# A change to a kernel

A Trainium2 kernel in Tile for eight cores. Each change is traced through the code before it is run; then its result is given, and at the end why.

## The inputs

From the reference program:

~~~python
D_MODEL = 4096
BATCH = 1
SEQ = 256
DEPTH = 1
MEM_LEN = 256
HEAD_DIM = 128
DIL_GROUPS = ((128, 1), (512, 4), (2048, 16))
ATTN_WIDTH = 3 * D_MODEL // 8
CONV_WIDTH = 3 * D_MODEL // 8
XATTN_WIDTH = D_MODEL // 4
MIX_WIDTH = ATTN_WIDTH + CONV_WIDTH + XATTN_WIDTH
N_ATTN_HEADS = ATTN_WIDTH // HEAD_DIM
HEADS_PER_DIL = N_ATTN_HEADS // len(DIL_GROUPS)
N_XATTN_HEADS = 4
XATTN_HEAD_DIM = XATTN_WIDTH // N_XATTN_HEADS
CONV_K = 3
IN_COLS = 4 * ATTN_WIDTH + 4 * CONV_WIDTH + 2 * XATTN_WIDTH
BLOCK = 128
ROPE_THETA = 10000.0
EPS = 1e-6
NEG_INF = -1e30
kernel_name = "hybrid_dilated_conv_memory_layer"
_drawn_inputs = setup_float32
def setup_float32(seed: int = 0) -> dict:
    key = jax.random.key(0)
    ks = jax.random.split(key, 10)
    f32 = jnp.float32
    x = jax.random.normal(ks[0], (BATCH, SEQ, D_MODEL), f32)
    mem = jax.random.normal(ks[1], (BATCH, MEM_LEN, D_MODEL), f32)
    pre_norm = 1.0 + 0.05 * jax.random.normal(ks[2], (DEPTH, D_MODEL), f32)
    w_in = jax.random.normal(ks[3], (DEPTH, D_MODEL, IN_COLS), f32) * D_MODEL ** -0.5
    conv_w = jax.random.normal(ks[4], (DEPTH, CONV_K, CONV_WIDTH), f32) * CONV_K ** -0.5
    mem_norm = 1.0 + 0.05 * jax.random.normal(ks[5], (DEPTH, D_MODEL), f32)
    w_mem_kv = jax.random.normal(ks[6], (DEPTH, D_MODEL, 2 * XATTN_WIDTH), f32) * D_MODEL ** -0.5
    w_out = jax.random.normal(ks[7], (DEPTH, MIX_WIDTH, D_MODEL), f32) * MIX_WIDTH ** -0.5
    post_norm = 1.0 + 0.05 * jax.random.normal(ks[8], (DEPTH, D_MODEL), f32)
    return {"x": x, "mem": mem, "pre_norm": pre_norm, "w_in": w_in, "conv_w": conv_w,
            "mem_norm": mem_norm, "w_mem_kv": w_mem_kv, "w_out": w_out,
            "post_norm": post_norm}
def setup_float32(seed=0):
    import zlib
    import numpy as np
    out = dict(_drawn_inputs(seed))
    spreads = {}
    factors = {'mem_norm': 8.0}
    for name, (base, spread) in spreads.items():
        noise = np.random.default_rng([zlib.crc32(name.encode()), seed]).standard_normal(out[name].shape)
        drawn = base * np.exp(spread * noise) if base else spread * noise
        out[name] = __import__('jax').numpy.asarray(drawn.astype(out[name].dtype))
    for name, factor in factors.items():
        out[name] = (out[name] * factor).astype(out[name].dtype)
    return out
def setup_inputs():
    return {k: jnp.asarray(v).astype(jnp.bfloat16) for k, v in setup_float32(0).items()}
~~~

## The kernel

This version passes the check below. Parts that the changes do not touch are left out, as marked.

~~~python
from contextlib import ExitStack
import ml_dtypes
import numpy as np
import concourse.bass as bass
from concourse import mybir
from concourse.libnrt import (
    PhysicalAddress,
    get_dma_mask_from_physical,
    logical_to_physical_core_id,
)
BF = mybir.dt.bfloat16
F32 = mybir.dt.float32
F16 = mybir.dt.float16
ALU = mybir.AluOpType
ACTF = mybir.ActivationFunctionType
AX = mybir.AxisListType
POOL = mybir.EngineType.Pool
EPS = 1e-6
D = 4096
S = 256
DEPTH_A = 5
DEPTH_B = 4
DEPTH_C = 3
KT = 32
def input_shard_spec():
    chip = ("core_a", "core_b", "hbm")
    return {
        "w_out": (None, None, chip),
        "post_norm": (None, chip),
        "mem": (None, None, chip),
        "mem_norm": (None, chip),
        "w_mem_kv": (None, chip, None),
    }
def _rope_tables():
    def cs(half, pos):
        inv = 1.0 / (10000.0 ** (np.arange(half, dtype=np.float64) / half))
        ang = inv[:, None] * np.asarray(pos, np.float64)[None, :]
        return np.cos(ang), np.sin(ang)
# ... lines 39 to 44 left out
    one, zero = np.ones((128, S)), np.zeros((128, S))
# ... lines 46 to 52 left out
def _masks():
    out = np.zeros((2, 128, 3, S), np.float32)
    j = np.arange(S)[None, :]
    for h in range(2):
        i = np.arange(128)[:, None] + 128 * h
        for g, dil in enumerate((1, 4, 16)):
            d = i - j
            ok = (d >= 0) & (d % dil == 0) & (d // dil <= 128)
            out[h, :, g, :] = np.where(ok, 0.0, -1e30)
    return out.reshape(2, 128, 3 * S)
def _arm_targets(arm, n=4):
    node = arm.node_id_4
    r = arm.logical % 8
    chip = arm.logical - r
    got = {}
    for q in range(n):
        ph = logical_to_physical_core_id(chip + r - r % n + q, node, trn_type="TRN2")
        got[q] = (
            PhysicalAddress.from_phys(ph),
            get_dma_mask_from_physical(int(arm) % 128, ph),
        )
    return r, got
def _split_engines(masks, counts):
    taken, got = 0, []
    for mask, n in zip(masks, counts):
        free = [e for e in range(16) if mask >> e & 1 and not taken >> e & 1][:n]
        assert len(free) == n, (masks, counts)
        m = sum(1 << e for e in free)
        taken |= m
        got.append(m)
    return got
def kernel(tc, ins, outs):
# ... lines 85 to 91 left out
    pre = ins["pre_norm"]
# ... lines 93 to 99 left out
    identf_d = nc.inline_tensor(ident_np, name="ident_f")
    ident_d = nc.inline_tensor(ident_np.astype(ml_dtypes.bfloat16), name="ident_b")
    sel_np = np.zeros((2, 128, 2), np.float32)
    sel_np[0, :, 0] = 1.0
    sel_np[1, :, 0] = 0.5
    sel_np[1, :, 1] = 0.5
    sel_d = nc.inline_tensor(sel_np, name="sel_tab")
    def core_idx(eng):
        pid = eng.partition_id()
        return eng.snap(pid // 2), eng.snap(pid // 4), eng.snap(pid % 4), eng.snap(pid % 2)
    with ExitStack() as es:
        consts = es.enter_context(tc.sbuf_pool(name="consts", bufs=1))
        wpool = es.enter_context(tc.sbuf_pool(name="wts", bufs=10))
        big = es.enter_context(tc.sbuf_pool(name="big", bufs=1))
        work = es.enter_context(tc.sbuf_pool(name="work", bufs=2))
        one = es.enter_context(tc.sbuf_pool(name="one", bufs=1))
        psum = es.enter_context(tc.psum_pool(name="ps", bufs=6))
        psum_t = es.enter_context(tc.psum_pool(name="pst", bufs=2))
        can1 = one.tile([128, 2816], BF, name="can1")
        can2 = one.tile([128, 2, 2, 2, 128], BF, name="can2")
        yAall = one.tile([128, 8, 5, 128], BF, name="yAall")
        can3 = one.tile([128, 2, 258], BF, name="can3")
        can4 = one.tile([128, 258], BF, name="can4")
        yTall = one.tile([128, 8, 2, 128], BF, name="yTall")
        yHall = one.tile([128, 8, 128], BF, name="yHall")
        mall = big.tile([128, 8, 516], BF, name="mall", tag="f0")
        mmsg = big.tile([128, 8, 516], BF, name="mmsg", tag="f1")
        ces = ExitStack()
        cc = ces.enter_context(
            tc.collective(
                replica_groups=groups,
                shared_outs=[t[:] for t in (can1, can2, can3, can4, yAall, yTall, yHall, mall)],
                sems=8,
            )
        )
        gam = consts.tile([32, 128], BF, name="gam")
        gmm = consts.tile([4, 128], BF, name="gmm")
        ident = consts.tile([128, 128], BF, name="ident")
        nc.scalar.dma_start(out=gmm[:], in_=memn[0].rearrange("(j p) -> j p", p=128))
        nc.scalar.dma_start(out=ident[:], in_=ident_d[:, :])
        nc.scalar.dma_start(out=gam[:], in_=pre[0].rearrange("(j p) -> j p", p=128))
        eps = consts.tile([128, 1], F32, name="eps")
        nc.gpsimd.memset(eps[:], EPS)
        j_s, s_s, m_s, h_s = core_idx(nc.sync)
        j_p, s_p, m_p, h_p = core_idx(nc.gpsimd)
        mhalf = consts.tile([128, 2], F32, name="mhalf")
        nc.gpsimd.memset(mhalf[:], -0.5)
        gcv = consts.tile([16, 128], BF, name="gcv")
        nc.vector.memset(gcv[:], 0.0)
        for t in range(3):
            nc.gpsimd.dma_start(
                out=gcv[5 * t : 5 * t + 3, :], in_=conv_w[:, bass.ds(j_p * 384 + t * 128, 128)]
            )
        sel = consts.tile([128, 2], F32, name="sel")
# ... lines 154 to 156 left out
        xn = [big.tile([128, D], BF, name="xn%d" % t) for t in range(2)]
        mn = one.tile([128, 2, 512], BF, name="mn", tag="mn")
        loads = []
        def load(dst, src, depth):
            ins_ = nc.sync.dma_start(out=dst, in_=src)
            if len(loads) >= 10:
                tc.add_manual_dep(
                    ins_.ins, loads[-depth].ins.name,
                    mybir.DependencyInfo(mybir.DependencyClass.Sync, mybir.DependencyReason.DATA),
                    reason="bounded queue",
                )
            loads.append(ins_)
        m_v = mem.rearrange("(t p) d -> p t d", p=128)
        wa = w_in[:, 0:6144].rearrange("(kt p) (m g s c) -> p kt m g s c", p=128, m=4, g=3, s=2)
        wx = w_in[:, 12288:14336].rearrange("(kt p) (q s b c) -> p kt q s b c", p=128, q=2, s=2, b=2)
        wm = w_mkv.rearrange("(kt p) c -> p kt c", p=128)
        wc = w_in[:, 6144:12288].rearrange("(kt p) (s c) -> p kt s c", p=128, s=4)
        wo = w_out.rearrange("(kt p) c -> p kt c", p=128)
        mq_s = nc.sync.snap(m_s // 2)
        identf = consts.tile([128, 128], F32, name="identf")
        tab = consts.tile([128, 6, S], F32, name="rope")
        tab16 = consts.tile([128, 6, S], F16, name="rope16")
        mask = consts.tile([128, 3 * S], BF, name="mask")
        gpost = consts.tile([128, 512], BF, name="gpost")
        def load_x(c):
            for t in range(2):
                load(
                    xn[t][:, c * 512 : (c + 1) * 512],
                    x[t * 128 : (t + 1) * 128, c * 512 : (c + 1) * 512],
                    DEPTH_A,
                )
        load(mn[:], m_v, DEPTH_A)
        w2 = []
        for c in range(2):
            w = wpool.tile([128, 4, 1024], BF, name="w")
            for e in range(4):
                load(
                    w[:, :, e * 256 : (e + 1) * 256],
                    wm[:, :, c * 1024 + e * 256 : c * 1024 + (e + 1) * 256], DEPTH_A)
            w2.append(w)
            if c == 0:
                load_x(0)
        w1 = []
        for c in range(8):
            w = wpool.tile([128, 4, 1024], BF, name="w")
            ks = slice(4 * c, 4 * c + 4)
            for g in range(3):
                load(
                    w[:, :, g * 256 : (g + 1) * 256],
                    wa[:, ks, bass.ds(m_s, 1), g, bass.ds(s_s, 1), :].rearrange(
                        "p k o i d -> p k (o i d)"
                    ), DEPTH_A)
                if g == (1 if c == 0 else 0) and c < 7:
                    load_x(c + 1)
            load(
                w[:, :, 768:1024],
                wx[
                    :, ks, bass.ds(mq_s, 1), bass.ds(s_s, 1), bass.ds(h_s, 1), :
                ].rearrange("p k o i b d -> p k (o i b d)"), DEPTH_A)
            w1.append(w)
            if c == 2:
                load(identf[:], identf_d[:, :], DEPTH_A)
                load(
                    tab16[:, 4:6],
                    rope_d[bass.ds(m_s, 1), 4:6].rearrange("o t p s -> p (o t) s"),
                    DEPTH_A,
                )
            if c == 5:
                load(
                    tab16[:, 0:4],
                    rope_d[bass.ds(m_s, 1), 0:4].rearrange("o t p s -> p (o t) s"),
# ... lines 228 to 233 left out
        while k0 < KT:
            n = min(5, KT - k0)
            w = wpool.tile([128, n, 2, 384], BF, name="w")
# ... lines 237 to 257 left out
        for pair in rows:
            w = wpool.tile([128, 8, 512], BF, name="w")
            for e in range(4):
                load(
                    w[:, 2 * e : 2 * e + 2],
                    pair[e // 2][:, 2 * (e % 2) : 2 * (e % 2) + 2, :],
                    DEPTH_C,
                )
            w5.append(w)
        wz = consts.tile([128, 256], BF, name="wz")
        nc.vector.memset(wz[:], 0.0)
        wps = psum_t.tile([128, 256], F32, name="tp")
        for n in range(17):
            nc.tensor.matmul(wps[:], lhsT=wz[:, 0:128], rhs=wz[:], start=True, stop=True)
        def per_partition(src, n, nm):
            ps = psum_t.tile([128, n], BF, name="tp")
            nc.tensor.transpose(ps[:], src[:], ident[0:n, 0:n])
            dst = consts.tile([128, n], F32, name=nm)
            nc.vector.tensor_copy(dst[:], ps[:])
            return dst
        gmT = per_partition(gmm, 4, "gmT")
        xT = big.tile([128, KT, S], BF, name="xT")
        def transpose_in(src, c0, dst, g, split=False):
            tp = psum_t.tile([128, 4, S], BF, name="tp")
            for k in range(4):
                for t in range(2):
                    col = c0 + k * 128
                    nc.tensor.transpose(
                        tp[:, k, t * 128 : (t + 1) * 128], src(t)[:, col : col + 128], ident[:]
                    )
            if split:
                for k in range(4):
                    nc.vector.tensor_scalar(
                        dst[:, k], tp[:, k], g[:, k : k + 1], None, op0=ALU.mult
                    )
                return
            nc.vector.tensor_tensor(
                out=dst, in0=tp[:], in1=g.unsqueeze(2).to_broadcast([128, 4, S]), op=ALU.mult
            )
        pe_order = ExitStack()
        pe_order.enter_context(tc.manual_schedule(engines={mybir.EngineType.PE, mybir.EngineType.Activation, mybir.EngineType.DVE}))
        def x_in(c):
            transpose_in(lambda t: xn[t], c * 512, xT[:, 4 * c : 4 * c + 4, :], gT[:, 4 * c : 4 * c + 4])
        def rstd(ss, nm):
            v = one.tile([128, 2], F32, name=nm + "v")
            nc.vector.tensor_scalar(v[:], ss[:], 1.0 / D, EPS, op0=ALU.mult, op1=ALU.add)
            nc.gpsimd.tensor_tensor(out=v[:], in0=v[:], in1=mhalf[:], op=ALU.pow)
            rb = one.tile([128, 2, 128], F32, name=nm + "rb", tag="rb")
            nc.vector.tensor_copy(rb[:], v[:].unsqueeze(2).to_broadcast([128, 2, 128]))
            return rb
        def on_all(rb, nm):
            bps = psum_t.tile([128, S], F32, name="tp")
            for t in range(2):
                nc.tensor.matmul(
                    bps[:, t * 128 : (t + 1) * 128], lhsT=rb[:, t], rhs=identf[:],
                    start=True, stop=True,
                )
            rbc = one.tile([128, S], F32, name=nm + "rbc")
            nc.vector.tensor_copy(rbc[:], bps[:])
            return rbc
        xsp = one.tile([128, 2, 8], F32, name="xsp")
        def x_sq(c):
            for t in range(2):
                junk = one.tile([128, 1024], BF, name="junk", tag="ctz")
                nc.scalar.activation(
                    junk[:, 0:512], xn[t][:, c * 512 : (c + 1) * 512], ACTF.Square,
                    accum_out=xsp[:, t, c : c + 1],
                )
        def th(ap):
            return ap.rearrange("p (t s) -> p t s", t=2)
        def rope_pair(a0, a1, cos, sin, outs_):
            for o, (p, q, op) in enumerate(((a0, a1, ALU.subtract), (a1, a0, ALU.add))):
                t1 = work.tile([128, 2, S], F32, name="t1")
                t2 = work.tile([128, 2, S], F32, name="t2")
                nc.vector.tensor_tensor(out=t1[:, 0], in0=p, in1=cos, op=ALU.mult)
                nc.vector.tensor_tensor(out=t2[:, 0], in0=q, in1=sin, op=ALU.mult)
                nc.vector.tensor_tensor(out=outs_[o], in0=th(t1[:, 0]), in1=th(t2[:, 0]), op=op)
        def group_exchange(dst_tile, moves, recv):
            for arm in tc.SwitchCoreId([POOL], n=256):
                r, tgt = _arm_targets(arm)
                lst = moves(r % 4)
                ms = _split_engines([tgt[q][1] for q, *_ in lst], [n for *_, n in lst])
                cc.remote_dma_fused(
                    [
                        bass.RemoteDMATransfer(
                            dma_engine_mask=m,
                            srcs=[s_],
                            dsts=[
                                bass.Dst(
                                    d_, rid=tgt[q][0].rid, pnc=tgt[q][0].pnc, write_sem=recv.sem
                                )
                            ],
                            alu_op=bass.HOSTGEN_ALU_COPY,
                        )
                        for (q, d_, s_, _), m in zip(lst, ms)
                    ]
                )
            cc.wait_inc(recv, 16, acquire=[dst_tile[:]])
        def f2(ap):
            return ap.rearrange("p a b -> p (a b)")
        def f3(ap):
            return ap.rearrange("p a b c -> p (a b c)")
        mT = one.tile([128, 4, S], BF, name="mT", tag="mR")
        transpose_in(lambda t: mn[:, t], 0, mT[:], gmT[:], True)
        for n in range(3):
            nc.tensor.matmul(wps[:], lhsT=wz[:, 0:128], rhs=wz[:], start=True, stop=True)
        gT = per_partition(gam, 32, "gT")
        for j in range(8):
            ps = psum.tile([128, 2, S], F32, name="acc")
# ... lines 367 to 381 left out
        ms = one.tile([128, 2], F32, name="ms")
        for t in range(2):
            junk = one.tile([128, 1024], BF, name="junk", tag="ctz")
            nc.scalar.activation(
                junk[:, 0:512], mn[:, t, :], ACTF.Square, accum_out=ms[:, t : t + 1]
            )
        msb = ms[:].unsqueeze(1).to_broadcast([128, 8, 2])
        nc.vector.tensor_copy(mmsg[:, :, 512:514], msb)
        nc.vector.tensor_tensor(
            out=mmsg[:, :, 514:516], in0=msb, in1=mmsg[:, :, 512:514], op=ALU.subtract
        )
        inc = cc.remote_dma_broadcast_einops(
            mall[:], mmsg[:], remote_sem=cc.sems[0], rearrange="R p S f -> S p R f"
        )
        cc.wait_inc(cc.sems[0], inc, acquire=[mall[:]])
        msum = one.tile([128, 2, S], F32, name="msum", tag="sc")
        mem_rows = {}
        def mem_sum(u):
            nc.vector.tensor_reduce(
                msum[:, u, :],
                mall[:, :, u * S : (u + 1) * S].rearrange("p r s -> p s r"),
                axis=AX.X,
                op=ALU.add,
            )
        def mem_rms():
            mss = one.tile([128, 2], F32, name="mss")
            nc.vector.tensor_reduce(
                mss[:],
                mall[:, :, 512:516].rearrange("p r (a t) -> p t r a", t=2),
                axis=AX.XY,
                op=ALU.add,
            )
            return rstd(mss, "m")
        def mem_tab(rb):
            rm = on_all(rb, "m")
            for q in range(4, 6):
                nc.gpsimd.tensor_tensor(out=tab[:, q, :], in0=tab16[:, q, :], in1=rm[:], op=ALU.mult)
        def mem_rope():
            mM = one.tile([128, 2, 2, 128], BF, name="mM", tag="mn")
            rope_pair(
                msum[:, 0, :], msum[:, 1, :], tab[:, 4, :], tab[:, 5, :],
                [mM[:, :, 0, :], mM[:, :, 1, :]],
            )
            def moves2(m):
                d_ = f3(can2[:, 1 - m // 2])
                return [(2 * (m % 2) + h, d_, f3(mM[:]), 8) for h in range(2)]
            group_exchange(can2, moves2, cc.sems[2])
        acc1 = [psum.tile([128, 2, S], F32, name="acc") for _ in range(4)]
        x_sq(0)
        for c in range(8):
            if 0 < c < 7:
                x_in(c + 1)
            if c < 7:
                x_sq(c + 1)
            if c == 3:
                rbm = mem_rms()
                mem_sum(0)
            if c == 4:
                mem_tab(rbm)
                mem_sum(1)
            if c == 5:
                mem_rope()
            if c == 6:
                xss = one.tile([128, 2], F32, name="xss")
                nc.vector.tensor_reduce(xss[:], xsp[:], axis=AX.X, op=ALU.add)
                rbx = rstd(xss, "x")
            if c == 7:
                rx = on_all(rbx, "x")
                for q in range(4):
                    nc.gpsimd.tensor_tensor(
                        out=tab[:, q, :], in0=tab16[:, q, :], in1=rx[:], op=ALU.mult
                    )
            steps = [(k, u) for k in range(4) for u in range(8)]
            if c in (0, 7):
                steps = [(k, 2 * v + e) for v in range(4) for k in range(4) for e in range(2)]
            for n_, (k, u) in enumerate(steps):
                if c == 0 and n_ == 8:
                    x_in(1)
                kk = 4 * c + k
                nc.tensor.matmul(
                    acc1[u // 2][:, u % 2, :],
                    lhsT=w1[c][:, k, u * 128 : (u + 1) * 128],
                    rhs=xT[:, kk, :],
                    start=(kk == 0 and u % 2 == 0),
                    stop=(kk == KT - 1),
                    skip_group_check=True,
                )
        fin = [big.tile([128, 8, 516], BF, name="fin%d" % t, tag="f%d" % t) for t in range(2)]
        for f in fin:
            nc.gpsimd.memset(f[:].bitcast(mybir.dt.uint32), 0)
        mR = one.tile([128, 2, 2, 3, 128], BF, name="mR", tag="mR")
        mX = one.tile([128, 2, 2, 128], BF, name="mX")
        def acc(u):
            return acc1[u // 2][:, u % 2, :]
        for g in range(3):
            t1 = work.tile([128, 2, S], F32, name="t1")
            t2 = work.tile([128, 2, S], F32, name="t2")
            def tb(q, lo, hi):
                return tab[lo:hi, q, :].unsqueeze(1).to_broadcast([hi - lo, 2, S])
# ... lines 481 to 496 left out
        def moves1(m):
            lst = []
            for q in range(4):
                a, h = divmod(q, 2)
                if m in (1, 2):
                    lst.append((q, cK if m == 1 else cV, f3(mR[:, a]), 3))
                else:
                    lst.append((q, cQ if m == 0 else cZ, f2(mR[:, a, h]), 3))
            for h in range(2):
                lst.append((2 * (m % 2) + h, cQX if m < 2 else cZX, f2(mX[:, h]), 2))
            return lst
        group_exchange(can1, moves1, cc.sems[1])
        yA = one.tile([128, 5, 128], BF, name="yA")
        def softmax(sc_ap, n, scale, nm):
            nmx = one.tile([128, 1], F32, name=nm + "nmx")
# ... lines 512 to 514 left out
            p = one.tile([128, n], BF, name=nm + "p")
            ssum = one.tile([128, 1], F32, name=nm + "sum")
# ... lines 517 to 519 left out
            rs = one.tile([128, 1], F32, name=nm + "rs")
            nc.vector.reciprocal(rs[:], ssum[:])
            dg = one.tile([128, 128], BF, name=nm + "dg", tag=nm + "dg")
# ... lines 523 to 525 left out
        def self_scores():
# ... lines 527 to 529 left out
            sc = one.tile([128, 3, S], F32, name="sc", tag="sc")
            sps0 = psum.tile([128, 2, S], F32, name="acc")
            sps1 = psum.tile([128, 2, S], F32, name="acc")
# ... lines 533 to 546 left out
            vps = psum_t.tile([128, 6, 128], BF, name="tp")
            for t in range(2):
                for g in range(3):
                    nc.tensor.transpose(vps[:, t * 3 + g, :], v4[:, t, g, :], ident[:])
            vt = one.tile([128, 6, 128], BF, name="vt")
            nc.vector.tensor_copy(vt[:], vps[:])
            att.update(p=p, dg=dg, vt=vt)
        def self_probs():
            p, dg = att["p"], att["dg"]
            pT = one.tile([128, 6, 128], BF, name="pT")
            for half in range(2):
                pps = psum.tile([128, 3, 128], F32, name="acc")
                for b in range(3):
                    blk = half * 3 + b
                    nc.tensor.matmul(
                        pps[:, b, :], lhsT=p[:, blk * 128 : (blk + 1) * 128], rhs=dg[:],
                        start=True, stop=True, skip_group_check=True,
                    )
                nc.scalar.copy(pT[:, half * 3 : half * 3 + 3, :], pps[:])
            zz = one.tile([128, 5, 128], F32, name="zz")
            zcat = can1[:, 1920:2304].rearrange("p (g s) -> p g s", g=3)
            nc.scalar.activation(zz[:, 0:3, :], zcat, ACTF.Tanh, scale=0.5)
            zxc = cZX.rearrange("p (g s) -> p g s", g=2)
            nc.scalar.activation(zz[:, 3:5, :], zxc, ACTF.Tanh, scale=0.5)
            nc.vector.scalar_tensor_tensor(
                out=zz[:, 0:3, :], in0=zz[:, 0:3, :], scalar=1.0, in1=zcat, op0=ALU.add, op1=ALU.mult
            )
            nc.vector.scalar_tensor_tensor(
                out=zz[:, 3:5, :], in0=zz[:, 3:5, :], scalar=1.0, in1=zxc, op0=ALU.add, op1=ALU.mult
            )
            att.update(pT=pT, zz=zz)
        def self_out():
            vt, pT, zz = att["vt"], att["pT"], att["zz"]
            ops = psum.tile([128, 3, 128], F32, name="acc")
# ... lines 581 to 590 left out
        def mem_scores():
# ... lines 592 to 594 left out
            xps = psum.tile([128, S], F32, name="acc")
            for t in range(2):
                for u in range(2):
                    nc.tensor.matmul(
                        xps[:, t * 128 : (t + 1) * 128], lhsT=qx[:, u, :], rhs=mk[:, t, u, :],
                        start=(u == 0), stop=(u == 1), skip_group_check=True,
                    )
            px, dgx = softmax(xps[:], S, 256.0**-0.5, "x")
            mvps = psum_t.tile([128, 4, 128], BF, name="tp")
            for t in range(2):
                for u in range(2):
                    nc.tensor.transpose(mvps[:, t * 2 + u, :], mv[:, t, u, :], ident[:])
            mvt = one.tile([128, 4, 128], BF, name="mvt")
            nc.vector.tensor_copy(mvt[:], mvps[:])
            att.update(px=px, dgx=dgx, mvt=mvt)
        def mem_probs():
            px, dgx = att["px"], att["dgx"]
            pxps = psum.tile([128, 2, 128], F32, name="acc")
            for t in range(2):
                nc.tensor.matmul(
                    pxps[:, t, :], lhsT=px[:, t * 128 : (t + 1) * 128], rhs=dgx[:],
                    start=True, stop=True, skip_group_check=True,
                )
            pxT = one.tile([128, 2, 128], BF, name="pxT")
            nc.scalar.copy(pxT[:], pxps[:])
            att.update(pxT=pxT)
        def mem_out():
            mvt, pxT, zz = att["mvt"], att["pxT"], att["zz"]
            oxps = psum.tile([128, 2, 128], F32, name="acc")
# ... lines 624 to 635 left out
            )
            cc.wait_inc(cc.sems[3], inc, acquire=[yAall[:]])
        def conv_half(a0, a1, n, nm):
            rb_ = rx[:].unsqueeze(1).to_broadcast([128, n, S])
            bz = one.tile([128, n, S], F32, name="cbz")
            nc.vector.tensor_tensor(out=bz[:], in0=a1, in1=rb_, op=ALU.mult)
            tz = one.tile([128, n, S], F32, name="ctz", tag="ctz")
            nc.scalar.activation(tz[:], bz[:], ACTF.Tanh, scale=0.5)
            nc.gpsimd.tensor_tensor(out=bz[:], in0=bz[:], in1=rb_, op=ALU.mult)
            nc.vector.tensor_scalar(
                tz[:], tz[:], sel[:, 1:2], sel[:, 0:1], op0=ALU.mult, op1=ALU.add
            )
            nc.vector.tensor_tensor(out=bz[:], in0=bz[:], in1=tz[:], op=ALU.mult)
            pr = one.tile([128, n, 2 + S], BF, name=nm + "pr")
            nc.vector.memset(pr[:, :, 0:2], 0.0)
            nc.vector.tensor_tensor(out=pr[:, :, 2 : 2 + S], in0=a0, in1=bz[:], op=ALU.mult)
            return pr
        def conv_moves(pr, dst, n):
            def moves(m):
                h = m % 2
                lst = []
                for q in range(2):
                    for t in range(n):
                        lst.append(
                            (m - h + q, dst[t][:, 0:130], pr[:, t, 128 * q : 128 * q + 130], 8 // n)
                            if h == 0
                            else (
                                m - h + q, dst[t][:, 130:258],
                                pr[:, t, 2 + 128 * q : 130 + 128 * q], 8 // n,
                            )
                        )
                return lst
            return moves
        def conv_y(src, ts, y):
            for src_, t, y_ in zip(src, ts, y):
                cwt = gcT[:, 5 * t : 5 * t + 3]
                tmp = work.tile([128, 128], F32, name="ccv")
                nc.vector.tensor_scalar(tmp[:], src_[:, 0:128], cwt[:, 0:1], None, op0=ALU.mult)
                for j in (1, 2):
                    nc.vector.scalar_tensor_tensor(
                        out=tmp[:], in0=src_[:, j : j + 128], scalar=cwt[:, j : j + 1], in1=tmp[:],
                        op0=ALU.mult, op1=ALU.add,
                    )
                nc.vector.tensor_tensor(out=y_, in0=tmp[:], in1=src_[:, 130:258], op=ALU.mult)
        gps = psum_t.tile([128, 16], BF, name="tp")
        nc.tensor.transpose(gps[:], gcv[:], ident[0:16, 0:16])
        gcT = consts.tile([128, 16], F32, name="gcT")
        nc.vector.tensor_copy(gcT[:], gps[:])
        acc3 = [psum.tile([128, 2, S], F32, name="acc") for _ in range(2)]
        hooks = {23: self_scores, 25: mem_scores, 29: self_probs, 31: mem_probs}
        for kk in range(KT):
            if kk in hooks:
                hooks[kk]()
            for q in range(2):
                for t in range(2):
                    nc.tensor.matmul(
                        acc3[q][:, t, :],
                        lhsT=w3[kk // 5][:, kk % 5, q, t * 128 : (t + 1) * 128],
                        rhs=xT[:, kk, :],
                        start=(kk == 0 and t == 0),
                        stop=(kk == KT - 1),
                        skip_group_check=True,
                    )
        dT = [can3[:, t] for t in range(2)]
        def conv_T_half():
            prT = conv_half(acc3[0][:], acc3[1][:], 2, "T")
            group_exchange(can3, conv_moves(prT, dT, 2), cc.sems[4])
        def conv_T_out():
            yT = one.tile([128, 2, 128], BF, name="yT")
            conv_y(dT, (0, 1), [yT[:, t] for t in range(2)])
            inc = cc.remote_dma_broadcast_einops(
                yTall[:], yT[:], remote_sem=cc.sems[5], repeat="R p t s -> S p R t s"
            )
            cc.wait_inc(cc.sems[5], inc, acquire=[yTall[:]])
        acc4 = psum.tile([128, 2, S], F32, name="acc")
        hooks = {2: self_out, 4: mem_out, 5: conv_T_half}
        for kk in range(KT):
            if kk in hooks:
                hooks[kk]()
            for q in range(2):
                nc.tensor.matmul(
                    acc4[:, q, :],
                    lhsT=w3[kk // 5][:, kk % 5, q, 256:384],
                    rhs=xT[:, kk, :],
                    start=(kk == 0 and q == 0),
                    stop=(kk == KT - 1),
                    skip_group_check=True,
                )
        prH = conv_half(acc4[:, 0:1, :], acc4[:, 1:2, :], 1, "H")
        group_exchange(can4, conv_moves(prH, [can4[:]], 1), cc.sems[7])
        def conv_H_out():
            yH = one.tile([128, 128], BF, name="yH")
            conv_y([can4[:]], (2,), [yH[:]])
            inc = cc.remote_dma_broadcast_einops(
                yHall[:], yH[:], remote_sem=cc.sems[6], repeat="R p s -> S p R s"
            )
            cc.wait_inc(cc.sems[6], inc, acquire=[yHall[:]])
        conv_T_out()
        conv_H_out()
        warm = consts.tile([128, 1], F32, name="warm")
        nc.scalar.activation(warm[:], eps[:], ACTF.Sqrt)
        PARTS = ((0, 384), (384, 512))
        po = [[psum.tile([128, b - a], F32, name="acc") for a, b in PARTS] for _ in range(2)]
        def project(t, lo_, hi_, parts=(0, 1)):
            order = []
            for kt in range(12):
                order.append((kt // 8, kt % 8, yAall[:, 2 * (kt % 4) + t, kt // 4, :]))
            for kt in range(8):
                order.append(
# ... lines 745 to 763 left out
        cc = ces.enter_context(
            tc.collective(replica_groups=groups, shared_outs=[f[:] for f in fin], sems=2)
        )
        def gather(t):
            msg = work.tile([128, 516], BF, name="msg")
            sqj = one.tile([128, 1024], BF, name="junk", tag="ctz")
# ... lines 770 to 778 left out
            for arm in tc.SwitchCoreId([POOL], n=256):
                r, tgt = _arm_targets(arm, 8)
                def send(q, slots, n, width):
                    pa, mask = tgt[q]
                    ms = _split_engines([mask] * len(slots), [n] * len(slots))
                    cc.remote_dma_fused(
                        [
                            bass.RemoteDMATransfer(
                                dma_engine_mask=m,
                                srcs=[msg[:, 0:width].bitcast(mybir.dt.uint32)],
                                dsts=[
                                    bass.Dst(
                                        fin[t][:, slot, 0:width].bitcast(mybir.dt.uint32), rid=pa.rid, pnc=pa.pnc,
                                        write_sem=recv.sem,
                                    )
                                ],
                                alu_op=bass.HOSTGEN_ALU_COPY,
                            )
                            for slot, m in zip(slots, ms)
                        ]
                    )
                send(0, [r], 8, 516)
                if r:
                    for e in range(4):
                        send(r, [2 * e, 2 * e + 1], 8, 4)
            cc.wait_inc(recv, 64, acquire=[fin[t][:]])
        def scale_of(t):
            parts = fin[t][:, :, 512:516].bitcast(F32)
            v = work.tile([128, 1], F32, name="fv")
            nc.vector.tensor_reduce(v[:], parts, axis=AX.XY, op=ALU.add)
            nc.scalar.activation(v[:], v[:], ACTF.Sqrt, scale=1.0 / D, bias=eps[:])
            nc.vector.reciprocal(v[:], v[:])
            return v
        def store(t, r0, n, ot):
            nc.sync.dma_start(
                out=out[t * 128 : (t + 1) * 128, r0 * 512 : (r0 + n) * 512],
                in_=ot[:, 0:n].rearrange("p r c -> p (r c)"),
            )
        def finish(t, v, r0, n):
            ot = wpool.tile([128, 4, 512], BF, name="w")
            nc.vector.scalar_tensor_tensor(
                out=ot[:, 0:n],
                in0=fin[t][:, r0 : r0 + n, 0:512],
                scalar=v[:],
                in1=xn[t][:, r0 * 512 : (r0 + n) * 512].rearrange("p (r c) -> p r c", r=n),
                op0=ALU.mult,
                op1=ALU.add,
            )
            store(t, r0, n, ot)
        def finish_pe_x(t, r0, n):
            got = []
            for r in range(r0, r0 + n):
                ps = psum.tile([128, 512], F32, name="acc")
                nc.tensor.matmul(
                    ps[:], lhsT=ident[:], rhs=xn[t][:, r * 512 : (r + 1) * 512],
                    start=True, stop=False,
                )
                got.append(ps)
            return got
        def finish_pe(t, v, r0, pieces, acc_):
            dv = one.tile([128, 128], BF, name="dv", tag="adg")
            nc.vector.tensor_scalar(dv[:], ident[:], v[:], None, op0=ALU.mult)
            r = 0
            for n in pieces:
                ot = wpool.tile([128, 4, 512], BF, name="w")
# ... lines 844 to 868 left out
~~~

## The check

Each version is built for the chip and then run in the instruction-level simulator with its race detector on. The run must end, and the outputs must be finite and agree with the reference within bounds. A version can fail by a data race, a semaphore race, a deadlock, NaN or inf, wrong values, a read of memory that it has not written, or a refusal by the build. The simulator fills memory that was never written with NaN and refuses most reads of bytes that still belong to an earlier tile. Tile gives a tile its slot at its first write; tiles of one tag take their slots in the order in which the code first writes them, while other ready work may be reordered; a deadlock over slots is found when the kernel is built.

## Change 1, to the kernel above

~~~diff
--- before.py
+++ after.py
@@ -9,6 +9,7 @@
     logical_to_physical_core_id,
 )
 BF = mybir.dt.bfloat16
+U32 = mybir.dt.uint32
 F32 = mybir.dt.float32
 F16 = mybir.dt.float16
 ALU = mybir.AluOpType
@@ -22,6 +23,7 @@
 DEPTH_B = 4
 DEPTH_C = 3
 KT = 32
+XS = 2048
 def input_shard_spec():
     chip = ("core_a", "core_b", "hbm")
     return {
@@ -106,7 +108,7 @@
     sel_d = nc.inline_tensor(sel_np, name="sel_tab")
     def core_idx(eng):
         pid = eng.partition_id()
-        return eng.snap(pid // 2), eng.snap(pid // 4), eng.snap(pid % 4), eng.snap(pid % 2)
+        return eng.snap(pid), eng.snap(pid // 2), eng.snap(pid // 4), eng.snap(pid % 4), eng.snap(pid % 2)
     with ExitStack() as es:
         consts = es.enter_context(tc.sbuf_pool(name="consts", bufs=1))
         wpool = es.enter_context(tc.sbuf_pool(name="wts", bufs=10))
@@ -123,25 +125,30 @@
         yTall = one.tile([128, 8, 2, 128], BF, name="yTall")
         yHall = one.tile([128, 8, 128], BF, name="yHall")
         mall = big.tile([128, 8, 516], BF, name="mall", tag="f0")
+        xg = big.tile([128, 8, 516], BF, name="xg")
         mmsg = big.tile([128, 8, 516], BF, name="mmsg", tag="f1")
         ces = ExitStack()
         cc = ces.enter_context(
             tc.collective(
                 replica_groups=groups,
-                shared_outs=[t[:] for t in (can1, can2, can3, can4, yAall, yTall, yHall, mall)],
-                sems=8,
+                shared_outs=[t[:] for t in (can1, can2, can3, can4, yAall, yTall, yHall, mall, xg)],
+                sems=9,
             )
         )
         gam = consts.tile([32, 128], BF, name="gam")
         gmm = consts.tile([4, 128], BF, name="gmm")
         ident = consts.tile([128, 128], BF, name="ident")
+        nc.scalar.dma_start(out=ident[:], in_=ident_d[:, :])
         nc.scalar.dma_start(out=gmm[:], in_=memn[0].rearrange("(j p) -> j p", p=128))
-        nc.scalar.dma_start(out=ident[:], in_=ident_d[:, :])
         nc.scalar.dma_start(out=gam[:], in_=pre[0].rearrange("(j p) -> j p", p=128))
         eps = consts.tile([128, 1], F32, name="eps")
         nc.gpsimd.memset(eps[:], EPS)
-        j_s, s_s, m_s, h_s = core_idx(nc.sync)
-        j_p, s_p, m_p, h_p = core_idx(nc.gpsimd)
+        i_s, j_s, s_s, m_s, h_s = core_idx(nc.sync)
+        i_p, j_p, s_p, m_p, h_p = core_idx(nc.gpsimd)
+        gxs = consts.tile([2, 128], BF, name="gxs")
+        nc.gpsimd.dma_start(
+            out=gxs[:], in_=pre[0, bass.ds(XS + i_p * 256, 256)].rearrange("(j p) -> j p", p=128)
+        )
         mhalf = consts.tile([128, 2], F32, name="mhalf")
         nc.gpsimd.memset(mhalf[:], -0.5)
         gcv = consts.tile([16, 128], BF, name="gcv")
@@ -166,6 +173,7 @@
                     reason="bounded queue",
                 )
             loads.append(ins_)
+            return ins_
         m_v = mem.rearrange("(t p) d -> p t d", p=128)
         wa = w_in[:, 0:6144].rearrange("(kt p) (m g s c) -> p kt m g s c", p=128, m=4, g=3, s=2)
         wx = w_in[:, 12288:14336].rearrange("(kt p) (q s b c) -> p kt q s b c", p=128, q=2, s=2, b=2)
@@ -196,6 +204,7 @@
             w2.append(w)
             if c == 0:
                 load_x(0)
+        xs = one.tile([128, 2, 256], BF, name="xs", tag="pT")
         w1 = []
         for c in range(8):
             w = wpool.tile([128, 4, 1024], BF, name="w")
@@ -206,7 +215,7 @@
                     wa[:, ks, bass.ds(m_s, 1), g, bass.ds(s_s, 1), :].rearrange(
                         "p k o i d -> p k (o i d)"
                     ), DEPTH_A)
-                if g == (1 if c == 0 else 0) and c < 7:
+                if g == (1 if c == 0 else 0) and c < 3:
                     load_x(c + 1)
             load(
                 w[:, :, 768:1024],
@@ -214,6 +223,12 @@
                     :, ks, bass.ds(mq_s, 1), bass.ds(s_s, 1), bass.ds(h_s, 1), :
                 ].rearrange("p k o i b d -> p k (o i b d)"), DEPTH_A)
             w1.append(w)
+            if c == 0:
+                load(
+                    xs[:],
+                    x[:, bass.ds(XS + i_s * 256, 256)].rearrange("(t p) d -> p t d", p=128),
+                    DEPTH_A,
+                )
             if c == 2:
                 load(identf[:], identf_d[:, :], DEPTH_A)
                 load(
@@ -266,7 +281,7 @@
             w5.append(w)
         wz = consts.tile([128, 256], BF, name="wz")
         nc.vector.memset(wz[:], 0.0)
-        wps = psum_t.tile([128, 256], F32, name="tp")
+        wps = psum.tile([128, 256], F32, name="acc")
         for n in range(17):
             nc.tensor.matmul(wps[:], lhsT=wz[:, 0:128], rhs=wz[:], start=True, stop=True)
         def per_partition(src, n, nm):
@@ -275,24 +290,25 @@
             dst = consts.tile([128, n], F32, name=nm)
             nc.vector.tensor_copy(dst[:], ps[:])
             return dst
-        gmT = per_partition(gmm, 4, "gmT")
-        xT = big.tile([128, KT, S], BF, name="xT")
-        def transpose_in(src, c0, dst, g, split=False):
-            tp = psum_t.tile([128, 4, S], BF, name="tp")
-            for k in range(4):
+        xT = big.tile([128, XS // 128, S], BF, name="xT")
+        def xk(kk):
+            if kk < XS // 128:
+                return xT[:, kk, :]
+            n = kk - XS // 128
+            return xg[:, n // 2, (n % 2) * S : (n % 2 + 1) * S]
+        def transpose_raw(src, c0, n):
+            tp = psum_t.tile([128, n, S], BF, name="tp")
+            for k in range(n):
                 for t in range(2):
                     col = c0 + k * 128
                     nc.tensor.transpose(
                         tp[:, k, t * 128 : (t + 1) * 128], src(t)[:, col : col + 128], ident[:]
                     )
-            if split:
-                for k in range(4):
-                    nc.vector.tensor_scalar(
-                        dst[:, k], tp[:, k], g[:, k : k + 1], None, op0=ALU.mult
-                    )
-                return
+            return tp
+        def transpose_in(src, c0, dst, g, n=4):
+            tp = transpose_raw(src, c0, n)
             nc.vector.tensor_tensor(
-                out=dst, in0=tp[:], in1=g.unsqueeze(2).to_broadcast([128, 4, S]), op=ALU.mult
+                out=dst, in0=tp[:], in1=g.unsqueeze(2).to_broadcast([128, n, S]), op=ALU.mult
             )
         pe_order = ExitStack()
         pe_order.enter_context(tc.manual_schedule(engines={mybir.EngineType.PE, mybir.EngineType.Activation, mybir.EngineType.DVE}))
@@ -315,7 +331,7 @@
             rbc = one.tile([128, S], F32, name=nm + "rbc")
             nc.vector.tensor_copy(rbc[:], bps[:])
             return rbc
-        xsp = one.tile([128, 2, 8], F32, name="xsp")
+        xsp = one.tile([128, 2, XS // 512], F32, name="xsp")
         def x_sq(c):
             for t in range(2):
                 junk = one.tile([128, 1024], BF, name="junk", tag="ctz")
@@ -358,7 +374,10 @@
         def f3(ap):
             return ap.rearrange("p a b c -> p (a b c)")
         mT = one.tile([128, 4, S], BF, name="mT", tag="mR")
-        transpose_in(lambda t: mn[:, t], 0, mT[:], gmT[:], True)
+        mps = transpose_raw(lambda t: mn[:, t], 0, 4)
+        gmT = per_partition(gmm, 4, "gmT")
+        for k in range(4):
+            nc.vector.tensor_scalar(mT[:, k], mps[:, k], gmT[:, k : k + 1], None, op0=ALU.mult)
         for n in range(3):
             nc.tensor.matmul(wps[:], lhsT=wz[:, 0:128], rhs=wz[:], start=True, stop=True)
         gT = per_partition(gam, 32, "gT")
@@ -385,15 +404,32 @@
             nc.scalar.activation(
                 junk[:, 0:512], mn[:, t, :], ACTF.Square, accum_out=ms[:, t : t + 1]
             )
-        msb = ms[:].unsqueeze(1).to_broadcast([128, 8, 2])
-        nc.vector.tensor_copy(mmsg[:, :, 512:514], msb)
-        nc.vector.tensor_tensor(
-            out=mmsg[:, :, 514:516], in0=msb, in1=mmsg[:, :, 512:514], op=ALU.subtract
-        )
-        inc = cc.remote_dma_broadcast_einops(
-            mall[:], mmsg[:], remote_sem=cc.sems[0], rearrange="R p S f -> S p R f"
-        )
-        cc.wait_inc(cc.sems[0], inc, acquire=[mall[:]])
+        def mem_share():
+            nc.vector.tensor_copy(
+                mmsg[:, :, 512:516].bitcast(F32), ms[:].unsqueeze(1).to_broadcast([128, 8, 2])
+            )
+            inc = cc.remote_dma_broadcast_einops(
+                mall[:].bitcast(U32), mmsg[:].bitcast(U32), remote_sem=cc.sems[0],
+                rearrange="R p S f -> S p R f",
+            )
+            cc.wait_inc(cc.sems[0], inc, acquire=[mall[:]])
+        def x_share():
+            gxT = per_partition(gxs, 2, "gxT")
+            xmsg = one.tile([128, 516], BF, name="xmsg", tag="zz")
+            transpose_in(
+                lambda t: xs[:, t], 0, xmsg[:, 0:512].rearrange("p (k s) -> p k s", k=2), gxT[:], 2
+            )
+            for t in range(2):
+                junk = one.tile([128, 1024], BF, name="junk", tag="ctz")
+                nc.scalar.activation(
+                    junk[:, 0:256], xs[:, t, :], ACTF.Square,
+                    accum_out=xmsg[:, 512 + 2 * t : 514 + 2 * t].bitcast(F32),
+                )
+            inc = cc.remote_dma_broadcast_einops(
+                xg[:].bitcast(U32), xmsg[:].bitcast(U32), remote_sem=cc.sems[8],
+                repeat="R p f -> S p R f",
+            )
+            cc.wait_inc(cc.sems[8], inc, acquire=[xg[:]])
         msum = one.tile([128, 2, S], F32, name="msum", tag="sc")
         mem_rows = {}
         def mem_sum(u):
@@ -407,8 +443,8 @@
             mss = one.tile([128, 2], F32, name="mss")
             nc.vector.tensor_reduce(
                 mss[:],
-                mall[:, :, 512:516].rearrange("p r (a t) -> p t r a", t=2),
-                axis=AX.XY,
+                mall[:, :, 512:516].bitcast(F32).rearrange("p r t -> p t r"),
+                axis=AX.X,
                 op=ALU.add,
             )
             return rstd(mss, "m")
@@ -429,23 +465,31 @@
         acc1 = [psum.tile([128, 2, S], F32, name="acc") for _ in range(4)]
         x_sq(0)
         for c in range(8):
-            if 0 < c < 7:
+            if 0 < c < 3:
                 x_in(c + 1)
-            if c < 7:
+            if c < 3:
                 x_sq(c + 1)
+            if c == 1:
+                x_share()
             if c == 3:
+                mem_share()
+            if c == 5:
                 rbm = mem_rms()
                 mem_sum(0)
-            if c == 4:
+            if c == 6:
                 mem_tab(rbm)
                 mem_sum(1)
-            if c == 5:
-                mem_rope()
-            if c == 6:
                 xss = one.tile([128, 2], F32, name="xss")
+                xsg = one.tile([128, 2], F32, name="xsg")
                 nc.vector.tensor_reduce(xss[:], xsp[:], axis=AX.X, op=ALU.add)
+                nc.vector.tensor_reduce(
+                    xsg[:], xg[:, :, 512:516].bitcast(F32).rearrange("p r t -> p t r"),
+                    axis=AX.X, op=ALU.add,
+                )
+                nc.vector.tensor_tensor(out=xss[:], in0=xss[:], in1=xsg[:], op=ALU.add)
                 rbx = rstd(xss, "x")
             if c == 7:
+                mem_rope()
                 rx = on_all(rbx, "x")
                 for q in range(4):
                     nc.gpsimd.tensor_tensor(
@@ -461,14 +505,14 @@
                 nc.tensor.matmul(
                     acc1[u // 2][:, u % 2, :],
                     lhsT=w1[c][:, k, u * 128 : (u + 1) * 128],
-                    rhs=xT[:, kk, :],
+                    rhs=xk(kk),
                     start=(kk == 0 and u % 2 == 0),
                     stop=(kk == KT - 1),
                     skip_group_check=True,
                 )
         fin = [big.tile([128, 8, 516], BF, name="fin%d" % t, tag="f%d" % t) for t in range(2)]
         for f in fin:
-            nc.gpsimd.memset(f[:].bitcast(mybir.dt.uint32), 0)
+            nc.gpsimd.memset(f[:].bitcast(U32), 0)
         mR = one.tile([128, 2, 2, 3, 128], BF, name="mR", tag="mR")
         mX = one.tile([128, 2, 2, 128], BF, name="mX")
         def acc(u):
@@ -553,7 +597,7 @@
             att.update(p=p, dg=dg, vt=vt)
         def self_probs():
             p, dg = att["p"], att["dg"]
-            pT = one.tile([128, 6, 128], BF, name="pT")
+            pT = one.tile([128, 6, 128], BF, name="pT", tag="pT")
             for half in range(2):
                 pps = psum.tile([128, 3, 128], F32, name="acc")
                 for b in range(3):
@@ -563,7 +607,7 @@
                         start=True, stop=True, skip_group_check=True,
                     )
                 nc.scalar.copy(pT[:, half * 3 : half * 3 + 3, :], pps[:])
-            zz = one.tile([128, 5, 128], F32, name="zz")
+            zz = one.tile([128, 5, 128], F32, name="zz", tag="zz")
             zcat = can1[:, 1920:2304].rearrange("p (g s) -> p g s", g=3)
             nc.scalar.activation(zz[:, 0:3, :], zcat, ACTF.Tanh, scale=0.5)
             zxc = cZX.rearrange("p (g s) -> p g s", g=2)
@@ -604,7 +648,7 @@
             for t in range(2):
                 for u in range(2):
                     nc.tensor.transpose(mvps[:, t * 2 + u, :], mv[:, t, u, :], ident[:])
-            mvt = one.tile([128, 4, 128], BF, name="mvt")
+            mvt = one.tile([128, 4, 128], BF, name="mvt", tag="mvt")
             nc.vector.tensor_copy(mvt[:], mvps[:])
             att.update(px=px, dgx=dgx, mvt=mvt)
         def mem_probs():
@@ -676,7 +720,8 @@
                         out=tmp[:], in0=src_[:, j : j + 128], scalar=cwt[:, j : j + 1], in1=tmp[:],
                         op0=ALU.mult, op1=ALU.add,
                     )
-                nc.vector.tensor_tensor(out=y_, in0=tmp[:], in1=src_[:, 130:258], op=ALU.mult)
+                last = nc.vector.tensor_tensor(out=y_, in0=tmp[:], in1=src_[:, 130:258], op=ALU.mult)
+            return last
         gps = psum_t.tile([128, 16], BF, name="tp")
         nc.tensor.transpose(gps[:], gcv[:], ident[0:16, 0:16])
         gcT = consts.tile([128, 16], F32, name="gcT")
@@ -691,7 +736,7 @@
                     nc.tensor.matmul(
                         acc3[q][:, t, :],
                         lhsT=w3[kk // 5][:, kk % 5, q, t * 128 : (t + 1) * 128],
-                        rhs=xT[:, kk, :],
+                        rhs=xk(kk),
                         start=(kk == 0 and t == 0),
                         stop=(kk == KT - 1),
                         skip_group_check=True,
@@ -716,7 +761,7 @@
                 nc.tensor.matmul(
                     acc4[:, q, :],
                     lhsT=w3[kk // 5][:, kk % 5, q, 256:384],
-                    rhs=xT[:, kk, :],
+                    rhs=xk(kk),
                     start=(kk == 0 and q == 0),
                     stop=(kk == KT - 1),
                     skip_group_check=True,
@@ -724,14 +769,28 @@
         prH = conv_half(acc4[:, 0:1, :], acc4[:, 1:2, :], 1, "H")
         group_exchange(can4, conv_moves(prH, [can4[:]], 1), cc.sems[7])
         def conv_H_out():
-            yH = one.tile([128, 128], BF, name="yH")
-            conv_y([can4[:]], (2,), [yH[:]])
+            yH = one.tile([128, 128], BF, name="yH", tag="mvt")
+            last = conv_y([can4[:]], (2,), [yH[:]])
             inc = cc.remote_dma_broadcast_einops(
                 yHall[:], yH[:], remote_sem=cc.sems[6], repeat="R p s -> S p R s"
             )
             cc.wait_inc(cc.sems[6], inc, acquire=[yHall[:]])
+            return last
         conv_T_out()
-        conv_H_out()
+        yH_last = conv_H_out()
+        for e in range(2):
+            for t in range(2):
+                ld = load(
+                    xn[t][:, XS + e * 1024 : XS + (e + 1) * 1024],
+                    x[t * 128 : (t + 1) * 128, XS + e * 1024 : XS + (e + 1) * 1024],
+                    DEPTH_C,
+                )
+                if not (e or t):
+                    tc.add_manual_dep(
+                        ld.ins, yH_last.ins.name,
+                        mybir.DependencyInfo(mybir.DependencyClass.Sync, mybir.DependencyReason.DATA),
+                        reason="after the sends",
+                    )
         warm = consts.tile([128, 1], F32, name="warm")
         nc.scalar.activation(warm[:], eps[:], ACTF.Sqrt)
         PARTS = ((0, 384), (384, 512))
@@ -785,10 +844,10 @@
                         [
                             bass.RemoteDMATransfer(
                                 dma_engine_mask=m,
-                                srcs=[msg[:, 0:width].bitcast(mybir.dt.uint32)],
+                                srcs=[msg[:, 0:width].bitcast(U32)],
                                 dsts=[
                                     bass.Dst(
-                                        fin[t][:, slot, 0:width].bitcast(mybir.dt.uint32), rid=pa.rid, pnc=pa.pnc,
+                                        fin[t][:, slot, 0:width].bitcast(U32), rid=pa.rid, pnc=pa.pnc,
                                         write_sem=recv.sem,
                                     )
                                 ],
~~~

### Trace

1. Hunks in order.
 - Names `U32`, `XS = 2048`; `core_idx` also returns `pid`.
 - New `xg` [128, 8, 516] in `big`, added to `shared_outs`; `sems` 8 to 9.
 - `ident` DMA issued first; new `gxs` [2, 128] loaded on Pool.
 - `load` returns its instruction; `xs` (tag `pT`) loaded after chunk 0; `load_x` only for chunks 0 to 3.
 - `wps` moves from `tp` to `acc`; `xT` shrinks to 16 k-tiles; `xk` picks `xT` or `xg`; `transpose_in` is split.
 - `xsp` has 4 columns; `gmT` is made after the `mn` transposes.
 - `mem_share` sends fp32 sums instead of two bf16 parts; `x_share` is new, with `xmsg` (tag `zz`) and `cc.sems[8]`.
 - Memory steps move to c = 3, 5, 6, 7; `xsg` is new.
 - Tags `pT`, `zz`, `mvt` are shared; `yH` takes `mvt`.
 - The upper half of `xn` is loaded after `conv_H_out`.

2. Coverage of x. `load_x(0)` stands in the `w2` loop; `c < 3` gives `load_x(1)`, `(2)`, `(3)`. That fills `xn` columns 0 to 2047. `x_sq(0)` and `c < 3` give squares 0 to 3, exactly the 4 columns of `xsp`. `x_in(1)` comes at c = 0, n_ = 8; `0 < c < 3` gives `x_in(2)`, `x_in(3)`. `x_in(0)` is not printed; it can only lie in the left-out lines 367 to 381, which the change does not touch. With it, `xT` rows 0 to 15 are full.

3. Does `xk` pick the right data above that? kk = 16: n = 0, `xg[:, 0, 0:256]`. kk = 17: columns 256:512 of slot 0. kk = 31: n = 15, slot 7, columns 256:512. Core `i` loads x columns 2048 + 256i to 2303 + 256i, two 128-wide blocks, which are k-tiles 16 + 2i and 17 + 2i. `xmsg[:, 0:512]` viewed `p (k s)` holds block k with s = 256 rows, so the layouts agree, provided that slot equals `pid`.

4. Slot equals pid? `project` reads `yAall[:, 2 * (kt % 4) + t, ...]`. A head is g*4 + 2s + a, held by core 4s + 2a + h, so its slot 2(2s + a) + h is `pid`. `x_share` uses the same form as `yHall`: `repeat="R p f -> S p R f"`. The gain `gxs` starts at `XS + i_p * 256` too. The largest end is 2048 + 7*256 + 256 = 4096, the end of the row.

5. Are all bytes of `xmsg` written before the send? The DVE multiply writes 0:512. Square with t = 0 writes 512:514 as one fp32 and t = 1 writes 514:516. Byte offsets 1024 and 1028 are multiples of 4, which the Trainium skill's SBUF page requires of fp32. The row is 1032 bytes, so the U32 view has 258 whole words. Both writers are engine instructions on tracked tiles, and the send follows them.

6. Who orders the remote bytes of `xg` before the first read? `cc.wait_inc(cc.sems[8], inc, acquire=[xg[:]])` stands in `x_share` at c = 1. The first read is kk = 16 at c = 4, and `xsg` reads at c = 6. Sem 8 is used nowhere else, and nine semaphores are declared. `xg` has its own tag and no later tenant, so no late write can strike another tile.

7. The fp32 sums for memory: `mmsg[:, :, 512:516].bitcast(F32)` is [128, 8, 2], matching `ms` broadcast. `mem_rms` reads `p t r` over X, eight cores summed into [128, 2]. `mem_sum` still reads only columns 0 to 511, so the fp32 halves are never read as bf16. `mmsg` columns 0:512 are filled in left-out, unchanged lines.

8. Could the moved exchanges block each other? Pool sends x at c = 1, then memory at c = 3, then `can2` at c = 7. The x send needs `xs`, `gxT` and two Squares, none of which needs remote data. The memory send needs `ms` and `mmsg`, made earlier. PE first waits for `xg` at c = 4, after its own x work; DVE first waits for `mall` at c = 5, after `mem_share`. All cores run the same order, so each send precedes every wait that needs it. At c = 7 `mem_rope` needs `tab` 4 and 5, multiplied on Pool at c = 6 before the wait on sem 2. The pow of `rstd(xss, "x")` is earlier in DVE's chain than `mem_rope`, so Pool must have run it before that exchange can be ready.

9. Tag `rb`, one slot: the memory `rb` is written at c = 5 and read by `on_all` in `mem_tab` at c = 6. The x `rb` is written after `mem_tab` in c = 6. Had the order been reversed, PE and DVE would have blocked; as printed the reader comes first.

10. Other shared tags. `pT`: `xs` is read last at c = 1, `pT` is written at kk = 29 of the third projection. `zz`: `xmsg` is read by the send, `zz` comes in `self_probs`. `mvt`: `mvt` is consumed by `mem_out` (partly left out) at kk = 4; `yH` is written after that whole loop. Sizes 1024, 1032 and 256 bytes fit under 1536, 2560 and 1024. `msum` holds tag `sc` until `mem_rope` at c = 7, before `sc` in `self_scores`.

11. PSUM. `wps` takes one of 6 `acc` slots until its three extra matmuls; the eight `ps` tiles cycle after it, and `acc1` needs four. With `tp`, `mps` and `gmT`'s tile fill both slots; `gT`'s transpose waits for one. DVE first copies `gmT`, which frees a slot independently of `gT`. No ring closes. The new `transpose_raw(…, 2)` output is 1 KiB, within a bank, and is read by DVE only after PE through tracked dependencies.

12. The late load: are upper `xn` columns read before it? `x_sq` and `x_in` stop at column 2047. The reader is `finish_pe_x`, defined later. The first of the four loads waits on `yH_last`, the last multiply into `yH`; that multiply needs `can4` and no upper `xn`. The four loads cover columns 2048 to 3071 and 3072 to 4095 for both t. `conv_y` binds `last` in every trip of its loop, so it is defined.

13. Space. The large terms: `xT` loses 8192 bytes and `xg` adds 8256. `gxs` adds 256, `yH` gives back 256, `gxT` and `xsg` add 8 each, `xsp` gives back 32. Net about 48 bytes, or some 100 with padding. The full total cannot be formed, because left-out lines allocate tiles.

14. Operand legality: Pool touches no PSUM in the new lines; the `xs` DMA keeps 128 partitions in dim 0; `tensor_scalar` into `mT` has one PSUM tensor and an SBUF pointer scalar, within the limit of one PSUM tensor input in the Trainium skill's PSUM page.

15. Weighing: no fault found. The riskiest new access is PE's read of `xg` from kk = 16, closed by `cc.wait_inc(cc.sems[8], inc, acquire=[xg[:]])` and by the slot-equals-`pid` mapping. The remaining doubt is the small space growth and the unseen lines. The forecast is a pass.

Verdict before the run: it passes the check (chance of passing: 81 in 100).

### Result

The version passed the check.

## Why change 1 passed

A near version deadlocked:

~~~text
concourse.bass_interp.DeadlockException: Deadlock detected!
Tile fin0_1053 (needed by I-1055, InstMemset from kernel.py::515) is waiting for a slot of tag 'f0' of pool 'big' (bufs=1); all of that tag's slots are held by mall_122.
Tile tp_312 (needed by I-313, InstMatmult from kernel.py::289) is waiting for a slot of tag 'tp' (without tag= or offset=, a tile's tag is its name) of pool 'pst' (bufs=2); all of that tag's slots are held by tp_280, tp_303.
[cut]
~~~

From that version to this one:

~~~diff
--- before.py
+++ after.py
@@ -282,5 +282,5 @@
         wz = consts.tile([128, 256], BF, name="wz")
         nc.vector.memset(wz[:], 0.0)
-        wps = psum_t.tile([128, 256], F32, name="tp")
+        wps = psum.tile([128, 256], F32, name="acc")
         for n in range(17):
             nc.tensor.matmul(wps[:], lhsT=wz[:, 0:128], rhs=wz[:], start=True, stop=True)
~~~

The tightest place is tag `tp` (2 slots) around the memory transposes. Change 1 moves `gmT = per_partition(gmm, 4, "gmT")` behind `mps = transpose_raw(...)`, so `mps` keeps its slot until the `tensor_scalar` multiplies, which need `gmT`. The line that keeps this right is `wps = psum.tile([128, 256], F32, name="acc")`: `mps` and the tile of `gmT` fill both `tp` slots, DVE copies `gmT`, and the ring moves on.

The near version has `wps` in `tp`. It names `tp_312`, needed by I-313 at kernel.py::289, which by the hunk's numbering is the transpose in `per_partition`; the holders `tp_280` and `tp_303` are `wps` and `mps`, the only `tp` tiles that the printed code makes before it; between `tp_303` and `tp_312` lie eight numbers, one for each transpose into `mps`. `wps` is still used by `for n in range(3)`, which stands after that transpose on PE, kept in order by `manual_schedule`; `mps` waits for `gmT`. Neither can be freed. The `fin0_1053` line, waiting for `mall_122`, is likely a consequence: the readers of `mall` sit behind the stuck transpose.

Before change 1 `gmT` preceded the memory transposes, and its copy freed its slot with `wps` still in `tp`. The rule, a slot is held until the tile's last access, comes from the language and the message. Tile finds the near version's deadlock while building, so nothing reaches a chip.

The trace in hindsight. No step that the forecast rests on is false. Step 9's aside, that PE and DVE would have blocked had the x `rb` been written before `mem_tab`, is not shown: the `on_all` matmuls read a memory `rb` that DVE has already written at c = 5, so DVE could have waited for them without PE waiting for DVE. Step 11 decided it: `wps` leaves `tp`, and "DVE first copies `gmT`, which frees a slot independently of `gT`" is the reason the ring stays open; it did not spell out that `wps` left in `tp` would have closed it. Step 13's recount holds: +64 for `xg` over `xT`, then +256 -256 +8 +8 -32, net 48 bytes, and the pass settles the space doubt. Steps 2 (`x_in(0)`), 7 (`mmsg` columns), 10 (`mem_out`) and 12 (the call of `finish_pe_x`) rest partly on left-out lines; the pass agrees with them in the simulator.

To carry over. When a change makes a small-ring PSUM tile wait for another tile of the same tag, count the slots held at that point, including warm-up tiles whose later uses stand behind the waiting instruction on the same ordered engine.
